# A change to a kernel

A Trainium2 kernel in raw Bass. Each change is traced through the code before it is run; then its result is given, and at the end why.

## The inputs

From the reference program:

~~~python
D_MODEL = 1024
BATCH = 1
SEQ = 512
DEPTH = 2
ATT_WIDTH = D_MODEL // 2
ATT_DIM = 64
ATT_HEADS = ATT_WIDTH // ATT_DIM
ATT_KV_HEADS = 2
KV_WIDTH = ATT_KV_HEADS * ATT_DIM
ROPE_DIM = ATT_DIM // 4
ROPE_THETA = 500000.0
CMP_BLOCK = 32
CMP_STRIDE = 16
SEL_BLOCK = 64
SEL_TOPK = 16
WINDOW = 512
Q_BLOCK = 128
FORCE_BONUS = 1.0e4
M_WIDTH = D_MODEL - ATT_WIDTH
M_HEADS = 4
M_DIM = M_WIDTH // M_HEADS
M_CHUNK = 64
M_CONV = 4
D_FF = ((8 * D_MODEL // 3 + 127) // 128) * 128
FFN_CONV = 3
RMS_EPS = 1e-6
IN_SIZES = (ATT_WIDTH, KV_WIDTH, KV_WIDTH, KV_WIDTH, KV_WIDTH, KV_WIDTH, KV_WIDTH,
            3 * ATT_HEADS, 2 * M_WIDTH, M_WIDTH, 2 * M_HEADS, M_WIDTH)
IN_COLS = sum(IN_SIZES)
kernel_name = 'hybrid_nsa_mlstm_convffn_adaln'
_drawn_inputs = setup_inputs
def setup_inputs(seed: int = 0) -> dict:
    key = jax.random.key(seed)
    ks = jax.random.split(key, 24)
    n = jax.random.normal
    L_ = DEPTH
    x = n(ks[0], (BATCH, SEQ, D_MODEL), jnp.float32)
    c = n(ks[1], (BATCH, D_MODEL), jnp.float32)
    offset = jax.random.randint(ks[2], (BATCH, 1), 0, 4096, dtype=jnp.int32)
    positions = offset + jnp.arange(SEQ, dtype=jnp.int32)[None, :]
    f_bias = jnp.linspace(3.0, 6.0, M_HEADS, dtype=jnp.float32)[None, :] + 0.1 * n(ks[3], (L_, M_HEADS))
    i_bias = 0.1 * n(ks[4], (L_, M_HEADS))
    return {
        'x': x,
        'c': c,
        'positions': positions,
        'norm1_g': 1.0 + 0.05 * n(ks[5], (L_, D_MODEL)),
        'norm2_g': 1.0 + 0.05 * n(ks[6], (L_, D_MODEL)),
        'ada_w': n(ks[7], (L_, D_MODEL, 6 * D_MODEL)) * (0.5 * D_MODEL ** -0.5),
        'ada_b': 0.02 * n(ks[8], (L_, 6 * D_MODEL)),
        'w_in': n(ks[9], (L_, D_MODEL, IN_COLS)) * D_MODEL ** -0.5,
        'cmp_pos': 0.1 * n(ks[10], (L_, 2, CMP_BLOCK, ATT_DIM)),
        'cmp_w1': n(ks[11], (L_, 2, CMP_BLOCK * ATT_DIM, ATT_DIM)) * (CMP_BLOCK * ATT_DIM) ** -0.5,
        'cmp_w2': n(ks[12], (L_, 2, ATT_DIM, ATT_DIM)) * ATT_DIM ** -0.5,
        'att_norm_g': 1.0 + 0.05 * n(ks[13], (L_, ATT_WIDTH)),
        'm_conv_w': n(ks[14], (L_, M_CONV, 2 * M_WIDTH)) * M_CONV ** -0.5,
        'm_conv_b': 0.02 * n(ks[15], (L_, 2 * M_WIDTH)),
        'm_gate_b': jnp.concatenate([i_bias, f_bias], axis=-1),
        'm_norm_g': 1.0 + 0.05 * n(ks[16], (L_, M_WIDTH)),
        'w_out': n(ks[17], (L_, D_MODEL, D_MODEL)) * D_MODEL ** -0.5,
        'ffn_up': n(ks[18], (L_, D_MODEL, 2 * D_FF)) * D_MODEL ** -0.5,
        'ffn_conv_w': n(ks[19], (L_, FFN_CONV, D_FF)) * FFN_CONV ** -0.5,
        'ffn_conv_b': 0.02 * n(ks[20], (L_, D_FF)),
        'ffn_down': n(ks[21], (L_, D_FF, D_MODEL)) * D_FF ** -0.5,
        'final_g': 1.0 + 0.05 * n(ks[22], (D_MODEL,)),
    }
def setup_inputs(seed=0):
    import zlib
    import numpy as np
    out = dict(_drawn_inputs(seed))
    spreads = {}
    factors = {'norm2_g': 2.8, 'att_norm_g': 3.295, 'm_conv_b': 8.0, 'm_norm_g': 3.756, 'ffn_conv_b': 8.0}
    for name, (base, spread) in spreads.items():
        noise = np.random.default_rng([zlib.crc32(name.encode()), seed]).standard_normal(out[name].shape)
        drawn = base * np.exp(spread * noise) if base else spread * noise
        out[name] = __import__('jax').numpy.asarray(drawn.astype(out[name].dtype))
    for name, factor in factors.items():
        out[name] = (out[name] * factor).astype(out[name].dtype)
    return out
~~~

## The kernel

This version passes the check below. Parts that the changes do not touch are left out, as marked.

~~~python
from contextlib import ExitStack
import numpy as np
import concourse.bass as bass
from concourse import mybir
dt = mybir.dt
F32, F32R, BF16 = dt.float32, dt.float32r, dt.bfloat16
ALU = mybir.AluOpType
ACT = mybir.ActivationFunctionType
AX = mybir.AxisListType
P = 128
D = 1024
T = 512
L = 2
KD = D // P
TT = T // P
F = 2816
KF = F // P
NH, DH, NG = 8, 64, 2
R = NH // NG
MH, MD = 4, 128
MC, FC = 4, 3
HALF = 8
CB, CS = 32, 16
NC = (T - CB) // CS + 1
NCP = NC + 1
# ... lines 26 to 44 left out
LOW = 32
# ... lines 46 to 49 left out
BLOCKS = [(t, g) for t in range(TT) for g in range(NG)]
# ... lines 51 to 53 left out
FIRST = [STEPS.index((b, 0)) for b in range(NBLK)]
# ... lines 55 to 69 left out
    before = [v for v in range(u) if slot_of(v) == slot_of(u)]
    return before[-1] + 1 if before else max(v for v in range(UNITS) if slot_of(v) == slot_of(u)) - UNITS + 1
def build(nc, x, c, positions, norm1_g, norm2_g, ada_w, ada_b, w_in, cmp_pos, cmp_w1, cmp_w2,
# ... lines 73 to 75 left out
    with ctx:
# ... lines 77 to 80 left out
        def place(name, shape, dtype=F32, at=None):
            size = int(np.prod(shape[1:])) * (2 if dtype == BF16 else 4)
            if at is None:
                if size >= 4 * LINE:
                    cursor[0] = aligned(cursor[0])
                at = cursor[0]
                cursor[0] += (size + 31) // 32 * 32
            return nc.alloc_sbuf_tensor_at(name, shape, dtype, offset=at)
# ... lines 89 to 106 left out
        ident = place("ident", [P, P])
# ... lines 108 to 111 left out
        ones = place("ones", [P, P])
# ... lines 113 to 123 left out
        cmask = place("cmask", [P, TT, NCP])
        branch = place("branch", [P, 2])
        own = place("own", [P, R])
        gate_b = place("gate_b", [MH, L, 2])
# ... lines 128 to 137 left out
            def place(self, name, shape, dtype=F32):
                size = (int(np.prod(shape[1:])) * 4 + 31) // 32 * 32
                if size >= LINE:
                    self.at = aligned(self.at)
                t = place(name, shape, dtype, at=self.at)
                self.at += size
                assert self.at <= self.stop, (name, self.at - self.stop)
                return t
# ... lines 146 to 151 left out
        v_sw = mix.place("v_sw", [P, TT, 2, NG, DH + 1])
        v_m = mix.place("v_m", [P, TT, MH, MD + 1])
        mixt_at = mix.at
        mixt = mix.place("mixt", [P, TT, D])
        a_mix = place("a_mix", [P, 2, SLOT], at=mixt_at)
        a_slot = [a_raw[:, 0, :], a_raw[:, 1, :], a_mix[:, 0, :], a_mix[:, 1, :]]
# ... lines 158 to 164 stand in the diff
        qe = place("qe", [P, 2, R, P], F32R, at=late + 4096)
        rt = place("rt", [P, 2, 14, 2 * TT, HALF], at=late)
        pT = place("pT", [P, TT, 2, P], at=late)
        gif = mix.place("gif", [P, TT, NGATE + 2 * MH])
        asum0 = place("asum0", [P, 2, T], at=mixt_at - 8256)
        a_mqk = place("a_mqk", [P, 2, SLOT], at=mqk_at)
# ... lines 171 to 177 left out
        pos_i = place("pos_i", [P, TT], dt.int32, at=late + 4096)
        ang = place("ang", [P, TT, HALF], at=late + 4096 + 64)
        angn = place("angn", [P, TT, HALF], at=late + 4096 + 64 + 128)
        posf = place("posf", [P, TT], at=late + 4096 + 64 + 256)
# ... lines 182 to 196 stand in the diff
        coef = att.place("coef", [P, 2, R])
        acol = att.place("acol", [P, 2, TT, MH])
        den = att.place("den", [P, 2, 2])
        ssq = att.place("ssq", [P, TT, NH + MH])
        ssq2 = att.place("ssq2", [P, TT, NH + MH])
        sqj = att.place("sqj", [P, MD])
# ... lines 203 to 206 left out
        bank = [psum[:, i, :] for i in range(8)]
# ... lines 208 to 215 left out
        s_cw = sem("s_cw")
# ... lines 217 to 232 left out
        s_ift, s_ib, s_ln, s_rows, s_col, s_acol = (sem(n) for n in
                                                    ("s_ift", "s_ib", "s_ln", "s_rows", "s_col", "s_acol"))
        s_tp, s_thi, s_tev = sem("s_tp"), sem("s_thi"), sem("s_tev")
        s_hid, s_hids, s_cmp, s_cmpev = sem("s_hid"), sem("s_hids"), sem("s_cmp"), sem("s_cmpev")
# ... lines 237 to 258 left out
        def block_q(tile, b):
            t, gr = BLOCKS[b]
            return tile[:, gr * R:(gr + 1) * R, t * P:(t + 1) * P]
# ... lines 262 to 297 left out
        def _(sp):
            for t in range(TT):
                sp.dma_start(xtok[:, t, :], x[0, t * P:(t + 1) * P, :]).then_inc(s_x, 16)
            sp.dma_start(gate_b[:], m_gate_b.rearrange("l (t h) -> h l t", t=2),
                         allow_slow_non_contiguous=True).then_inc(s_pos, 16)
            for i in (2, 3, 0, 1, 4, 5, 6, 7):
                sp.dma_start(a_early[i].rearrange("p (k n) -> p k n", k=KD // 2),
                             ada_w.rearrange("l (k p) n -> l p k n", p=P)
                             [0, :, i % 2 * 4:i % 2 * 4 + 4, i // 2 * T:(i // 2 + 1) * T]).then_inc(s_e[i], 16)
            def load(l, u, parts):
                parts = list(parts)
                sp.wait_ge(s_used, l * UNITS + slot_need(u) + CREDIT)
                for dst, src in parts:
                    sp.dma_start(dst, src).then_inc(s_w[slot_of(u)], 16)
            def slot(u, k, n):
                return w_raw[:, slot_of(u), 0:k * n].rearrange("p (k n) -> p k n", k=k)
            def load_rows(l, u, w, col, n):
                half = (u % 2) * 4
                src = w.rearrange("l (k p) n -> l p k n", p=P)
                for i in range(2):
                    yield (slot(u, 4, n)[:, 2 * i:2 * i + 2, :],
                           src[l, :, half + 2 * i:half + 2 * i + 2, col:col + n])
# ... lines 320 to 327 left out
            def load_ada(j):
                sp.wait_ge(s_aused, EARLY)
                sp.dma_start(a_slot[j % ARING].rearrange("p (k n) -> p k n", k=KD // 2), ada_rows(0, j))\
                    .then_inc(s_a[j % ARING], 16)
            def load_out(j):
                i = j - AIN
                if i < 2:
                    sp.wait_ge(s_ST, NZ)
                elif i == 2:
                    sp.wait_ge(s_asq, NBLK)
                elif i < 5:
                    sp.wait_ge(s_mS, MH * TT)
                else:
                    sp.wait_ge(s_aused, j - 5 + 1)
                sp.dma_start(a_out[i % 5].rearrange("p (k n) -> p k n", k=KD // 2), ada_rows(0, j))\
                    .then_inc(s_e[i], 16)
            def load_next(n):
                l, j = divmod(AOUT + n, AUNITS)
                for i in range(2):
                    if n == 0:
                        sp.wait_ge(s_mixm, MH)
                    else:
                        sp.wait_ge(s_nused, 2 * (n - 1) + i + 1)
                    sp.dma_start(a_half[i].rearrange("p (k n) -> p k n", k=2), ada_rows(l, j)[:, 2 * i:2 * i + 2, :])\
                        .then_inc(s_n[i], 16)
            def load_w_in(l, u):
                if u < 4:
                    load(l, u, load_rows(l, u, w_in, (u // 2) * 512, 512))
                elif u < 6:
                    half = (u % 2) * 4
                    src = w_in.rearrange("l (k p) n -> l p k n", p=P)
                    dst = slot(u, 4, 288)
                    load(l, u, [(dst[:, :, 0:280], src[l, :, half:half + 4, 1024:1304]),
                                (dst[:, :, 280:288], src[l, :, half:half + 4, C_IF:C_IF + 8])])
# ... lines 362 to 369 left out
                            (dst[:, :, P:2 * P], src[l, :, :, F + j * P:F + (j + 1) * P])])
            for l in range(L):
                for u in range(RAW):
                    load_w_in(l, u)
# ... lines 374 to 386 stand in the diff
                            load_out(j)
                    load(l, u, load_cols(l, u, w_out, (u - U_OUT) * 256, 0, KD))
                    if l == 0 and u == U_OUT + 3:
                        for j in range(AIN + 6, AOUT):
# ... lines 391 to 404 left out
            for c8 in range(KD):
                sp.wait_ge(s_yev, c8 + 1)
                sp.dma_start(out[0].rearrange("(t p) n -> p t n", p=P)[:, :, c8 * P:(c8 + 1) * P],
                             otok[:, :, c8 * P:(c8 + 1) * P]).then_inc(s_out, 16)
            sp.wait_ge(s_out, 16 * KD)
        @block.gpsimd
        def _(pool):
            g = nc.gpsimd
            g.memset(ident[:], 0.0)
# ... lines 414 to 416 left out
            g.memset(ones[:], 1.0)
# ... lines 418 to 420 left out
            for m in (ident, identb):
# ... lines 422 to 427 left out
            g.affine_select(out=cmask[:], in_=cmask[:], compare_op=ALU.is_ge, fill=NEG, base=-(CB - 1),
                            pattern=[[P, TT], [-CS, NCP]], channel_multiplier=1)
            pool.drain().then_inc(s_const, 1)
            pool.drain().then_inc(s_flo, CREDIT)
            def low(l, u):
                pool.wait_ge(s_hi, l * UNITS + u + 1)
                g.tensor_tensor(w_lo[:, slot_of(u), :], w_raw[:, slot_of(u), :],
                                w_hi[:, u % HI, :].bitcast(F32), ALU.subtract).then_inc(s_lo, 1)
            def low_by_quarters(l, u):
                pool.wait_ge(s_hi, l * UNITS + u + 1)
                for i in range(4):
                    at = slice(i * T, (i + 1) * T)
                    last = g.tensor_tensor(w_lo[:, slot_of(u), at], w_raw[:, slot_of(u), at],
                                           w_hi[:, u % HI, at].bitcast(F32), ALU.subtract)
# ... lines 442 to 444 left out
            def low_part(l, u, n):
                pool.wait_ge(s_hi, l * UNITS + u + 1)
                g.tensor_tensor(w_lo[:, slot_of(u), 0:n], w_raw[:, slot_of(u), 0:n],
                                w_hi[:, u % HI, 0:n].bitcast(F32), ALU.subtract).then_inc(s_lo, 1)
            def square(first, norm, c8):
# ... lines 450 to 453 left out
                else:
                    g.tensor_tensor(sq[:], xT[:, c8, :], xT[:, c8, :], ALU.mult)
                    pool.drain()
                    g.tensor_tensor(hm[:, 2, :], hm[:, 2, :], sq[:], ALU.add)
# ... lines 458 to 462 left out
            for l in range(L):
# ... lines 464 to 475 left out
                for b in range(2, NBLK):
                    g.tensor_tensor(block_q(qm, b), block_q(qk, b).bitcast(F32),
                                    ones[:, 0:1].unsqueeze(2).broadcast_to([P, R, P]), ALU.mult).then_inc(s_qm, 1)
# ... lines 479 to 519 left out
        def _(act):
# ... lines 521 to 547 left out
            def high(l, u, n=SLOT):
# ... lines 549 to 553 left out
                s.activation(w_hi[:, u % HI, 0:n], w_raw[:, r, 0:n], ACT.Copy).then_inc(s_hi, 1)
# ... lines 555 to 561 left out
            def norm_root(norm):
                act.wait_ge(s_ms, norm)
                s.activation(root[:], ms[:], ACT.Sqrt, bias=eps[:, 0:1], scale=1.0 / D).then_inc(s_rt, 1)
            def norm_high(chunks, shift, l, u):
                for c8 in range(KD):
# ... lines 567 to 569 left out
                    s.activation(h_hi[:, c8, :], hm[:, c8 % 3, :], ACT.Identity,
                                 bias=mod[:, shift + c8:shift + c8 + 1]).then_inc(s_hhi, 1)
# ... lines 572 to 577 left out
            s.activation(root[:], ms[:], ACT.Sqrt, bias=eps[:, 0:1], scale=1.0 / D).then_inc(s_rt, 1)
            act.wait_ge(s_pall, 1)
            s.activation(cact[:], par_all[:].rearrange("p a b -> p (a b)")[:, CROW:CROW + KD], ACT.Silu)\
                .then_inc(s_cact, 1)
            for c8 in range(KD):
                act.wait_ge(s_xT, c8 + 1)
                s.activation(xT[:, c8, :], bank[c8 % 6], ACT.Copy).then_inc(s_xu, 1)
            rope_tables()
            high(0, 0)
            for l in range(L):
# ... lines 588 to 590 left out
                def conv_first(c8):
                    s.activation(mqk[:, c8, :], bank[c8 % 4], ACT.Identity, bias=par[:, MB + c8:MB + c8 + 1],
                                 scale=par[:, MW + 3 * KD + c8:MW + 3 * KD + c8 + 1]).then_inc(s_cv1, 1)
                def conv_silu(c8):
                    act.wait_ge(s_cv2, l * 2 * MH + c8 + 1)
                    s.activation(mqk[:, c8, :], mqk[:, c8, :], ACT.Silu).then_inc(s_cv3, 1)
                def high_of(j, scale):
                    act.wait_ge(s_tp, l * NJ + (j - J_K + 4 if j >= J_K else j + 8) + 1)
                    b = T_BANK[(j - J_K + 4 if j >= J_K else j + 8) % 4]
                    s.activation(qk[:, j, :], bank[b], ACT.Copy, scale=scale).then_inc(s_thi, 1)
# ... lines 601 to 605 left out
                def max_rows(b):
# ... lines 607 to 609 left out
                    rows = bank[4 + b if b < 2 else 2 * (FIRST[b] % 2)][DH:DH + 2 * R, 0:P]
                    for h in range(R):
                        last = s.activation(low_q(b)[DH:DH + 2 * R, h, :], rows, ACT.Copy,
                                            scale=own[DH:DH + 2 * R, h:h + 1])
                    last.then_inc(s_nrow, 1)
                for u in range(U_OUT):
# ... lines 616 to 622 left out
                    if u == U_MV + 1:
                        for t in range(TT):
                            projected(act, l, 3, t)
                            s.activation(v_m[:, t, :, 0:MD], bank[t].rearrange("p (h d) -> p h d", h=MH), ACT.Copy)\
# ... lines 627 to 629 left out
                    if u == 1:
                        for t in range(TT):
                            projected(act, l, 0, t)
                            s.activation(tok[:, 0:NH, t, :].rearrange("p h (s d) -> p h s d", s=2),
                                         bank[t].rearrange("p (h s d) -> p h s d", h=NH, s=1)
                                         .broadcast_to([P, NH, 2, DH]), ACT.Copy).then_inc(s_qev, 1)
                    if u == U_OUT - 1:
                        for b in range(2):
                            s.activation(low_q(b), block_q(qk, b).bitcast(F32), ACT.Copy)
# ... lines 639 to 641 left out
                    if u >= U_MQK:
                        unit_used(act, l, u)
                        for c8 in (2 * (u - U_MQK), 2 * (u - U_MQK) + 1):
                            conv_first(c8)
                            if c8 >= MH:
# ... lines 647 to 665 stand in the diff
                for z, (b, kb) in enumerate(STEPS):
                    if z == 13:
                        for c8 in range(2, 2 * MH):
                            conv_silu(c8)
                    if z == 15:
                        high(l, U_OUT + 1)
                    act.wait_ge(s_ST, l * NZ + z + 1)
                    if z >= 2:
                        act.wait_ge(s_PV, l * NZ + z - 1)
                    s.activation(pt[:, z % 2], psum[:, 2 * (z % 2):2 * (z % 2) + 2, :], ACT.Exp).then_inc(s_exp, 1)
                    if z + 2 < NZ and STEPS[z + 2][1] == 0:
# ... lines 677 to 685 stand in the diff
                    s.activation(h_hi[:, c8, :], bank[c8 % 4], ACT.Copy,
                                 scale=par[:, MG + c8:MG + c8 + 1]).then_inc(s_mhi, 1)
                for h in range(MH + 1):
                    if h < MH:
                        for j in range(TT):
# ... lines 691 to 695 left out
                            s.activation(mw[:, z % 3, 0:n], mix_pair(z)[1][:, 0:n], ACT.Exp,
                                         bias=acol[:, 0, j, h:h + 1]).then_inc(s_mW, 1)
                    if h == 1:
                        act.wait_ge(s_asq, l * NBLK + NBLK)
                        s.activation(ssq2[:, :, 0:NH], ssq[:, :, 0:NH], ACT.Sqrt, bias=eps[:, 0:1],
                                     scale=1.0 / DH).then_inc(s_rt2, 1)
# ... lines 702 to 711 left out
                s.activation(ssq2[:, :, NH:], ssq[:, :, NH:], ACT.Sqrt, bias=eps[:, 0:1], scale=1.0 / MD)\
# ... lines 713 to 721 left out
                def hidden_step(l, f):
                    unit_used(act, l, U_UP + f)
                    a_ps = pair(f % 3)[0]
                    s.activation(fy[:, f % 2, :], a_ps, ACT.Identity, bias=par[:, FB + f:FB + f + 1],
                                 scale=par[:, FW + 2 * KF + f:FW + 2 * KF + f + 1]).then_inc(s_y1, 1)
                    act.wait_ge(s_y2, l * KF + f + 1)
                    s.activation(fy[:, f % 2, :], fy[:, f % 2, :], ACT.Silu).then_inc(s_z, 1)
                    act.wait_ge(s_fv, l * KF + f + 1 + CREDIT)
                    s.activation(hid_hi[:, f, :], ft[:, f % 2, :], ACT.Copy).then_inc(s_fhi, 1)
# ... lines 731 to 740 left out
            for c8 in range(KD):
                act.wait_ge(s_yT, c8 + 1)
                s.activation(otok[:, :, c8 * P:(c8 + 1) * P],
                             bank[c8 % 4].rearrange("p (t n) -> p t n", t=TT), ACT.Copy).then_inc(s_yev, 1)
        @block.vector
        def _(dve):
# ... lines 747 to 785 left out
            def rstd(n):
                if n:
                    dve.wait_ge(s_ss, n)
                    v.tensor_reduce(out=ms[:], in_=bank[7][:, 0:3 * TT].rearrange("p (s t) -> p t s", t=TT),
                                    axis=AX.X, op=ALU.add).then_inc(s_ms, 1)
# ... lines 791 to 793 left out
                v.tensor_tensor(diag[:], ident[:].unsqueeze(1).broadcast_to([P, TT, P]),
                                ms[:].unsqueeze(2).broadcast_to([P, TT, P]), ALU.mult).then_inc(s_dg, 1)
            def norm(l, n, chunks, which):
# ... lines 797 to 800 left out
                for c8 in range(KD + 1):
# ... lines 802 to 807 left out
                    if c8 >= 1:
                        b = c8 - 1
                        dve.wait_ge(s_hhi, chunks + b + 1)
                        v.scalar_tensor_tensor(out=h_lo[:, b, :], in0=hm[:, b % 3, :],
                                               scalar=mod[:, shift + b:shift + b + 1],
                                               in1=h_hi[:, b, :].bitcast(F32),
                                               op0=ALU.add, op1=ALU.subtract).then_inc(s_hlo, 1)
            def x_update(l, gate, before=None):
                for q in range(4):
# ... lines 817 to 822 left out
                    for e in range(2):
# ... lines 824 to 827 left out
                        v.scalar_tensor_tensor(out=xT[:, c8, :], in0=ps, scalar=mod[:, gate + c8:gate + c8 + 1],
                                               in1=xT[:, c8, :], op0=ALU.mult, op1=ALU.add).then_inc(s_xu, 1)
            def early(j):
                cols, acc = a_early[j].rearrange("p (k n) -> p k n", k=KD // 2), bank[2]
# ... lines 832 to 845 left out
            def ada(unit):
                g, half = divmod(unit, 2)
# ... lines 848 to 858 left out
                cols, acc = src.rearrange("p (k n) -> p k n", k=KD // 2), bank[7]
# ... lines 860 to 884 left out
            def modulation(n, c0, c1):
                dve.wait_ge(s_ag, n)
                v.tensor_tensor(mod[:, c0:c1], bank[6][:, c0:c1], par[:, AB + c0:AB + c1], ALU.add)
                dve.drain()
                if c0 < 16 <= c1:
                    v.scalar_tensor_tensor(out=am[:, 0, :], in0=mod[:, 8:16], scalar=1.0, in1=par[:, N1:N1 + KD],
                                           op0=ALU.add, op1=ALU.mult)
                if c0 < 40 <= c1:
                    v.scalar_tensor_tensor(out=am[:, 1, :], in0=mod[:, 32:40], scalar=1.0, in1=par[:, N2:N2 + KD],
                                           op0=ALU.add, op1=ALU.mult)
# ... lines 895 to 906 left out
            for l in range(L):
# ... lines 908 to 912 left out
                def doubled(j, t, src):
                    return v.tensor_copy(tok[:, j:j + NG, t, :].rearrange("p g (s d) -> p g s d", s=2),
                                         src.rearrange("p (g s d) -> p g s d", g=NG, s=1)
                                         .broadcast_to([P, NG, 2, DH]))
                for unit in range(EARLY, AIN) if l == 0 else ():
                    ada(unit)
                for i in range(TT, 3 * TT):
# ... lines 920 to 922 left out
                    if group == 1:
# ... lines 924 to 926 left out
                        last = v.tensor_copy(v_sw[:, t, 0, :, 0:DH],
                                             ps[:, 384:512].rearrange("p (g d) -> p g d", g=NG))
                    else:
                        doubled(J_K + 2, t, ps[:, 0:128])
                        v.tensor_copy(v_sw[:, t, 1, :, 0:DH], ps[:, 128:256].rearrange("p (g d) -> p g d", g=NG))
# ... lines 932 to 938 left out
                cosb, sinb = (m[:].rearrange("p t s d -> p (t s) d").unsqueeze(1)
                              .broadcast_to([P, 14, 2 * TT, HALF]) for m in (cos, sin))
# ... lines 941 to 946 left out
                v.tensor_tensor(x1, x1, rt[:, 1], ALU.subtract)
                v.tensor_tensor(x2, x2, rt[:, 0], ALU.add)
                dve.drain().then_inc(s_rope, 1)
                if l == 0:
# ... lines 951 to 965 stand in the diff
                    for half in range(2):
                        p0, p1 = half * DH, (half + 1) * DH
                        src = bank[T_BANK[n]][p0:p1, :].rearrange("p (n c s) -> p n c s", s=2, c=CS // 2)
                        for ab in range(2):
                            col = CP + n // 2 * CS + ab * (CS // 2)
                            last = v.tensor_tensor(
                                xab[p0:p1, n, ab, :].rearrange("p (n c) -> p n c", c=CS // 2), src[:, :, :, half],
                                par[p0:p1, col:col + CS // 2].unsqueeze(1).broadcast_to([DH, NCP, CS // 2]),
                                ALU.add)
                    last.then_inc(s_tev, 1)
                for n in range(4):
                    dve.wait_ge(s_thi, l * (NJ - 4) + n + 1)
                    v.tensor_tensor(qk[0:DH, J_X + n, :], bank[T_BANK[n]][0:DH, :], qk[0:DH, J_K + n, :].bitcast(F32),
                                    ALU.subtract)
                    br = n // NG
                    v.tensor_copy(qk[DH:P, J_X + n, :], branch[DH:P, br:br + 1].broadcast_to([DH, T]))\
                        .then_inc(s_tev, 1)
                for h in range(NH):
                    dve.wait_ge(s_thi, l * (NJ - 4) + 4 + h + 1)
                    low = qk[DH:P, h, :]
                    v.scalar_tensor_tensor(out=low, in0=bank[T_BANK[h % 4]][DH:P, :], scalar=DH ** -0.5,
                                           in1=low.bitcast(F32), op0=ALU.mult, op1=ALU.subtract).then_inc(s_tev, 1)
                def conv_tap(c0, k):
                    sh = MC - 1 - k
                    for c8 in (c0, c0 + 1):
# ... lines 991 to 994 left out
                        last = v.scalar_tensor_tensor(
                            out=mqk[:, c8, sh:T], in0=(bank[c8 % 4] if c0 < MH else craw[c8 - MH])[:, 0:T - sh],
                            scalar=par[:, MW + k * KD + c8:MW + k * KD + c8 + 1], in1=mqk[:, c8, sh:T],
                            op0=ALU.mult, op1=ALU.add)
# ... lines 999 to 1007 left out
                v.tensor_copy(kcmp[:].rearrange("p g n -> p (g n)"), bank[5][:, 0:NG * NCP])
                for r in range(R):
                    last = v.tensor_copy(vcmp[r * NCP:(r + 1) * NCP, :, r, :],
                                         bank[5][r * NCP:(r + 1) * NCP, 64:64 + NG * DH]
                                         .rearrange("p (g d) -> p g d", g=NG))
                last.then_inc(s_cmpev, 1)
                for t in range(TT):
                    dve.wait_ge(s_cS, l * TT + t + 1)
                    v.tensor_tensor(csc[:, t], bank[4 + t][:, 0:NH * NCP].rearrange("p (h n) -> p h n", h=NH),
                                    cmask[:, t, :].unsqueeze(1).broadcast_to([P, NH, NCP]), ALU.add)
# ... lines 1018 to 1022 left out
                for t in range(TT):
                    v.tensor_tensor(csc[:, t], csc[:, t], cmx[:, t, :].unsqueeze(2).broadcast_to([P, NH, NCP]),
                                    ALU.subtract).then_inc(s_csub, 1)
                conv_rest(2)
                dve.wait_ge(s_cexp, l * TT + TT)
                v.tensor_reduce(out=csum[:], in_=csc[:], axis=AX.X, op=ALU.add)
# ... lines 1029 to 1041 left out
                for t in range(TT):
                    dve.wait_ge(s_cO, l * TT + t + 1)
                    v.tensor_tensor(mixt[:, t, 0:T].rearrange("p (h d) -> p h d", h=NH),
                                    bank[C_BANK[t]].rearrange("p (h d) -> p h d", h=NH),
                                    csum[:, t, :].unsqueeze(2).broadcast_to([P, NH, DH]), ALU.mult)\
                        .then_inc(s_cev, 1)
# ... lines 1048 to 1065 stand in the diff
                    b, h = MAXES[m]
                    t, gr = BLOCKS[b]
                    n = (t + 1) * P
                    for i, e in enumerate(max_events(m)):
                        dve.wait_ge(s_S, l * NE + e + 1)
# ... lines 1071 to 1078 left out
                def gated(b):
                    t, gr = BLOCKS[b]
# ... lines 1081 to 1084 left out
                    v.tensor_tensor(coef[:], coef[:],
                                    gates[:, t, gr * R:(gr + 1) * R, 1:3].rearrange("p h b -> p b h"), ALU.mult)
# ... lines 1087 to 1089 left out
                    v.tensor_tensor(t12[:, b % 2], ps[:, :, :, 0:DH],
                                    coef[:].unsqueeze(3).broadcast_to([P, 2, R, DH]), ALU.mult)\
                        .then_inc(s_gated, 1)
                def squares(b):
                    t, gr = BLOCKS[b]
                    dve.wait_ge(s_comb, l * NBLK + b + 1)
                    v.tensor_reduce(out=ssq[:, t, gr * R:(gr + 1) * R], in_=sqb[:], axis=AX.X, op=ALU.add)\
                        .then_inc(s_asq, 1)
                for z, (b, kb) in enumerate(STEPS):
# ... lines 1099 to 1110 left out
                def mixer_low(c8):
                    dve.wait_ge(s_mhi, l * KD + c8 + 1)
                    v.scalar_tensor_tensor(out=h_lo[:, c8, :], in0=bank[c8 % 4],
                                           scalar=par[:, MG + c8:MG + c8 + 1], in1=h_hi[:, c8, :].bitcast(F32),
                                           op0=ALU.mult, op1=ALU.subtract).then_inc(s_mlo, 1)
                def head_out(h):
                    for e in range(2):
                        dve.wait_ge(s_mO, l * 8 + 2 * h + e + 1)
                        ps = bank[6 + e][:, 0:2 * (MD + 1)].rearrange("p (t d) -> p t d", t=2)
                        v.scalar_tensor_tensor(out=den[:, e, :], in0=ps[:, :, MD], scalar=-1.0,
                                               in1=acol[:, 1, 2 * e:2 * e + 2, h], op0=ALU.mult, op1=ALU.max)
# ... lines 1122 to 1174 left out
                def hidden_step(l, f):
# ... lines 1176 to 1182 left out
                    v.scalar_tensor_tensor(out=y[:, 2:T], in0=a_ps[:, 0:T - 2],
                                           scalar=par[:, FW + f:FW + f + 1], in1=y[:, 2:T],
                                           op0=ALU.mult, op1=ALU.add).then_inc(s_y2, 1)
# ... lines 1186 to 1211 left out
        def _(pe):
# ... lines 1213 to 1248 left out
            def spread(n):
                pe.wait_ge(s_dg, n + 1)
                m(bank[7], ones[:], diag[:].rearrange("p t q -> p (t q)"), start=True, stop=True).then_inc(s_rb, 1)
# ... lines 1252 to 1348 left out
            for l in range(L):
# ... lines 1350 to 1358 left out
                def transpose_chunk(n):
# ... lines 1360 to 1368 left out
                    for t in range(TT):
                        last = nc.tensor.transpose(bank[T_BANK[n % 4]][:, t * P:(t + 1) * P], tok[:, j, t, :],
                                                   ident[:])
                    last.then_inc(s_tp, 1)
                def gate_rows():
                    pe.wait_ge(s_pev, l * 2 * TT + 2 * TT)
                    for i, b in enumerate((5, 7)):
                        for t in range(TT):
# ... lines 1377 to 1400 stand in the diff
                    if t == 0:
                        pe.wait_ge(s_cmpev, l + 1)
                    for h in range(NH):
                        last = m(bank[4 + t][:, h * NCP:(h + 1) * NCP], qk[:, h, t * P:(t + 1) * P].bitcast(F32),
                                 kcmp[:, h // R, :], start=True, stop=True)
                    last.then_inc(s_cS, 1)
                def compressed_transposes(t):
                    pe.wait_ge(s_cexp, l * TT + TT)
                    for g in range(NG):
                        at = (t % 2) * 256 + g * P
                        last = nc.tensor.transpose(bank[4 + t // 2][:, at:at + P],
                                                   csc[:, t, g * R:(g + 1) * R, :].rearrange("p r n -> p (r n)"),
                                                   ident[:])
                    last.then_inc(s_cT, 1)
                def compressed_outputs(t):
                    pe.wait_ge(s_cTev, l * 2 + (2 if t >= 2 else t // 2 + 1))
                    for g in range(NG):
                        last = m(bank[C_BANK[t]][:, g * R * DH:(g + 1) * R * DH], pT[:, t, g, :],
                                 vcmp[:, g].rearrange("p r d -> p (r d)"), start=True, stop=True)
                    last.then_inc(s_cO, 1)
# ... lines 1421 to 1430 stand in the diff
                    t, gr = BLOCKS[b]
                    keys, q = (t + 1) * P, qk[:, gr * R + h, t * P:(t + 1) * P]
                    for i, e in enumerate(max_events(n)):
                        if e < 2:
# ... lines 1435 to 1437 left out
                        if n < WHOLE:
                            ps = bank[6 + e % 2][:, 0:2 * keys].rearrange("p (b n) -> p b n", b=2)
                            m(ps, q, qk[:, J_K + gr:J_K + gr + 3:2, 0:keys], start=True, stop=False)
                            last = m(ps[:, :, t * P:keys], identb[:], tri[:].unsqueeze(1).broadcast_to([P, 2, P]),
                                     start=False, stop=True)
                        else:
                            ps = bank[6 + e % 2]
                            m(ps[:, 0:keys], q, qk[:, J_K + 2 * i + gr, 0:keys], start=True, stop=False)
                            last = m(ps[:, t * P:keys], identb[:], tri[:], start=False, stop=True)
                        last.then_inc(s_S, 1)
                def max_rows(b):
                    pe.wait_ge(s_nm, l * NE + max_events(R * b + R - 1)[-1] + 1)
                    m(bank[4 + b if b < 2 else 2 * (FIRST[b] % 2)][DH:DH + 2 * R, 0:P], nmx[:, b, :], ident[:],
# ... lines 1451 to 1457 left out
                    for n in range(5 + 3 * kk, min(8 + 3 * kk, NJ)):
                        transpose_chunk(n)
                def beside_mqk(i, kk):
                    if i == 0:
# ... lines 1462 to 1469 stand in the diff
                            compressed()
                        if kk >= 4:
                            compressed_scores(kk - 4)
                    elif i == 2:
# ... lines 1474 to 1498 left out
                def key_scores(z):
                    b, kb = STEPS[z]
                    t, gr = BLOCKS[b]
# ... lines 1502 to 1510 left out
                    for br in range(2):
                        ps = bank[2 * (z % 2) + br].rearrange("p (h q) -> p h q", h=R)
                        m(ps, qk[:, J_K + 2 * br + gr, keys], block_q(qk, b), start=True, stop=False)
                        last = m(ps, qk[:, J_X + 2 * br + gr, keys], low_q(b), start=False, stop=kb < t)
                        if kb == t:
                            last = m(ps, identb[:], triT[:].unsqueeze(1).broadcast_to([P, R, P]),
                                     start=False, stop=True)
                    last.then_inc(s_ST, 1)
                def values(z):
                    b, kb = STEPS[z]
                    t, gr = BLOCKS[b]
                    if kb == 0 and b:
                        pe.wait_ge(s_gated, l * NBLK + b)
                    for br in range(2):
                        for h in range(R):
                            last = m(bank[4 + br][:, h * (DH + 1):(h + 1) * (DH + 1)],
                                     pt[:, z % 2, br, h * P:(h + 1) * P], v_sw[:, kb, br, gr, :],
                                     start=(kb == 0 and h == 0), stop=(kb == t), skip_group_check=True)
                    last.then_inc(s_PV, 1)
                def sources(z):
                    h, j = z // TT, z % TT
                    n = (TT - j) * P
                    if z == 0:
                        pe.wait_ge(s_cv3, l * 2 * MH + 2 * MH)
                        pe.wait_ge(s_acol, l + 1)
# ... lines 1536 to 1677 left out
~~~

## The check

Each version is built for the chip and then run in the instruction-level simulator with its race detector on. The run must end, and the outputs must be finite and agree with the reference within bounds. A version can fail by a data race, a semaphore race, a deadlock, NaN or inf, wrong values, a read of memory that it has not written, or a refusal by the build. The simulator fills memory that was never written with NaN and refuses most reads of bytes that still belong to an earlier tile.

## Change 1, to the kernel above

~~~diff
--- before.py
+++ after.py
@@ -158,7 +158,7 @@
         mqk_at = mix.at
         mqk = mix.place("mqk", [P, 2 * MH, T])
         xab = place("xab", [P, 4, 2, CS // 2 * NCP], at=mqk_at)
-        w1 = place("w1", [P, 2, CB // 2, DH], at=mqk_at + 8192)
+        w1 = place("w1", [P, CB // 2, 2, DH], at=mqk_at + 8192)
         arow = mix.place("arow", [P, T], F32R)
         late = mix.at
         pt = mix.place("pt", [P, 2, 2, T])
@@ -182,15 +182,16 @@
         invf = place("invf", [P, HALF], at=late + 4096 + 64 + 288)
         over = place("over", [P, TT, HALF], at=late + 4096 + 64 + 320)
         att = Region(ada_at, union)
-        ib, fb, fe, brow = (att.place(n, [MH, T]) for n in ("ib", "fb", "fe", "brow"))
-        mrow = fe
+        gates2 = att.place("gates2", [LOW + MH, T])
+        ib, mrow = gates2[0:MH, :], gates2[LOW:LOW + MH, :]
+        fb, fe, brow = (att.place(n, [MH, T])[:] for n in ("fb", "fe", "brow"))
         gat = att.place("gat", [P, TT, NGATE])
         csc = place("csc", [P, TT, NH, NCP], at=hm_at)
         hidk = att.place("hidk", [DH, NG, NCP])
-        hidv = att.place("hidv", [DH, NG, 4, NCP])
+        hidv = att.place("hidv", [P, NG, 4, NCP])
         kcmp = att.place("kcmp", [P, NG, NCP])
         vcmp = att.place("vcmp", [P, NG, R, DH])
-        w2 = att.place("w2", [DH, 2, DH])
+        w2 = att.place("w2", [P, DH])
         cmx = att.place("cmx", [P, TT, NH])
         csum = att.place("csum", [P, TT, NH])
         nmx = att.place("nmx", [P, NBLK, 2 * R])
@@ -374,13 +375,13 @@
                 for j in range(EARLY, AIN) if l == 0 else ():
                     load_ada(j)
                 for i in range(2):
-                    sp.dma_start(w1[:, i, :, :], cmp_w1.rearrange("l i (c p) j -> l p i c j", p=P)[l, :, i])\
+                    sp.dma_start(w1[:, :, i, :], cmp_w1.rearrange("l i (c p) j -> l p i c j", p=P)[l, :, i])\
                         .then_inc(s_cw, 16)
                 for u in range(RAW, U_OUT):
                     load_w_in(l, u)
                     if u == 11:
                         sp.wait_ge(s_aused, AIN if l == 0 else 2 * AUNITS)
-                        sp.dma_start(w2[:], cmp_w2.rearrange("l i j d -> l j i d")[l]).then_inc(s_cw, 16)
+                        sp.dma_start(w2[:], cmp_w2.rearrange("l i j d -> l (i j) d")[l]).then_inc(s_cw, 16)
                 for u in range(U_OUT, U_UP):
                     if l == 0 and u == U_OUT + 3:
                         for j in range(AIN, AIN + 6):
@@ -647,19 +648,19 @@
                                 s.activation(craw[c8 - MH], bank[c8 % 4], ACT.Copy).then_inc(s_craw, 1)
                     if u == U_MQK:
                         act.wait_ge(s_hid, l + 1)
-                        hid_ps = bank[4][0:DH, 0:4 * NCP].rearrange("p (i g n) -> p i g n", i=2, g=NG)
-                        s.activation(hidk[:, :, 0:NC], hid_ps[:, 0, :, 0:NC], ACT.Silu)
+                        hid_ps = bank[4][:, 0:4 * NCP].rearrange("p (i g n) -> p i g n", i=2, g=NG)
+                        s.activation(hidk[:, :, 0:NC], hid_ps[0:DH, 0, :, 0:NC], ACT.Silu)
                         for gr in range(NG):
-                            last = s.activation(hidv[:, gr, :, 0:NC],
-                                                hid_ps[:, 1, gr:gr + 1, 0:NC].broadcast_to([DH, 4, NC]), ACT.Silu)
+                            last = s.activation(hidv[DH:P, gr, :, 0:NC],
+                                                hid_ps[DH:P, 1, gr:gr + 1, 0:NC].broadcast_to([DH, 4, NC]), ACT.Silu)
                         last.then_inc(s_hids, 1)
                     if u == U_MQK + 1:
                         for c8 in (0, 1):
                             conv_silu(c8)
                         act.wait_ge(s_ib, l + 1)
-                        s.activation(fe[:], fe[:], ACT.Exp, scale=-1.0)
+                        s.activation(fe, fe, ACT.Exp, scale=-1.0)
                         act.drain()
-                        s.activation(fe[:], fe[:], ACT.Ln, bias=ones[0:MH, 0:1]).then_inc(s_ln, 1)
+                        s.activation(fe, fe, ACT.Ln, bias=ones[0:MH, 0:1]).then_inc(s_ln, 1)
                         for t in range(TT):
                             act.wait_ge(s_csub, l * TT + t + 1)
                             s.activation(csc[:, t], csc[:, t], ACT.Exp).then_inc(s_cexp, 1)
@@ -677,9 +678,9 @@
                         max_rows(STEPS[z + 2][0])
                     if z == NZ - 2:
                         act.wait_ge(s_col, l + 1)
-                        cols = bank[6][:, 0:2 * TT * MH].rearrange("p (i t h) -> p i t h", i=2, t=TT)
-                        s.activation(acol[:, 0], cols[:, 0], ACT.Copy)
-                        s.activation(acol[:, 1], cols[:, 1], ACT.Exp, scale=-1.0).then_inc(s_acol, 1)
+                        cols = bank[6][:, 0:TT * (LOW + MH)].rearrange("p (t h) -> p t h", t=TT)
+                        s.activation(acol[:, 0], cols[:, :, 0:MH], ACT.Copy)
+                        s.activation(acol[:, 1], cols[:, :, LOW:LOW + MH], ACT.Exp, scale=-1.0).then_inc(s_acol, 1)
                         act.drain()
                 def mixer_high(c8):
                     act.wait_ge(s_mT, l * KD + c8 + 1)
@@ -951,15 +952,16 @@
                     modulation(AIN // 2, 16, 24)
                 v.memset(hidk[:], 0.0)
                 v.memset(arow[:].bitcast(F32), 0.0)
-                v.memset(hidv[:], 0.0)
+                v.memset(gates2[:], 0.0)
+                v.memset(hidv[DH:P], 0.0)
                 v.memset(vcmp[:], 0.0)
                 dve.wait_ge(s_ift, l + 1)
-                v.tensor_scalar(ib[:], bank[5][0:MH, :], gate_b[:, bass.ds(l, 1), 0:1].rearrange("h a b -> h (a b)"),
+                v.tensor_scalar(ib, bank[5][0:MH, :], gate_b[:, bass.ds(l, 1), 0:1].rearrange("h a b -> h (a b)"),
                                 None, ALU.add)
-                v.tensor_scalar(fb[:], bank[7][0:MH, :], gate_b[:, bass.ds(l, 1), 1:2].rearrange("h a b -> h (a b)"),
+                v.tensor_scalar(fb, bank[7][0:MH, :], gate_b[:, bass.ds(l, 1), 1:2].rearrange("h a b -> h (a b)"),
                                 None, ALU.add)
                 dve.drain()
-                v.scalar_tensor_tensor(out=fe[:], in0=fb[:], scalar=-1.0, in1=fb[:], op0=ALU.mult, op1=ALU.max)
+                v.scalar_tensor_tensor(out=fe, in0=fb, scalar=-1.0, in1=fb, op0=ALU.mult, op1=ALU.max)
                 dve.drain().then_inc(s_ib, 1)
                 for n in range(4):
                     dve.wait_ge(s_tp, l * NJ + n + 1)
@@ -1048,18 +1050,18 @@
                 def gate_scan():
                     dve.wait_ge(s_ln, l + 1)
                     one = ones[0:MH, 0:1].broadcast_to([MH, T])
-                    v.scalar_tensor_tensor(out=fb[:], in0=fb[:], scalar=0.0, in1=fe[:], op0=ALU.min, op1=ALU.subtract)
+                    v.scalar_tensor_tensor(out=fb, in0=fb, scalar=0.0, in1=fe, op0=ALU.min, op1=ALU.subtract)
                     dve.drain()
-                    v.tensor_tensor_scan(brow[:], one, fb[:], 0.0, ALU.mult, ALU.add)
+                    v.tensor_tensor_scan(brow, one, fb, 0.0, ALU.mult, ALU.add)
                     dve.drain()
-                    v.tensor_tensor(ib[:], ib[:], brow[:], ALU.subtract)
+                    v.tensor_tensor(ib, ib, brow, ALU.subtract)
                     dve.drain()
-                    v.tensor_tensor_scan(fb[:], one, ib[:], -3.0e38, ALU.mult, ALU.max)
+                    v.tensor_tensor_scan(fb, one, ib, -3.0e38, ALU.mult, ALU.max)
                     dve.drain()
-                    v.tensor_tensor(mrow[:], brow[:], fb[:], ALU.add)
-                    v.tensor_scalar(arow[0:MH, :], fb[:], -1.0, None, ALU.mult)
+                    v.tensor_tensor(mrow, brow, fb, ALU.add)
+                    v.tensor_scalar(arow[0:MH, :], fb, -1.0, None, ALU.mult)
                     dve.drain()
-                    v.scalar_tensor_tensor(out=arow[LOW:LOW + MH, :], in0=fb[:], scalar=-1.0,
+                    v.scalar_tensor_tensor(out=arow[LOW:LOW + MH, :], in0=fb, scalar=-1.0,
                                            in1=arow[0:MH, :].bitcast(F32), op0=ALU.mult, op1=ALU.subtract)
                     dve.drain().then_inc(s_rows, 1)
                 def maxima(m):
@@ -1377,24 +1379,22 @@
                             last = nc.tensor.transpose(bank[b][0:MH, t * P:(t + 1) * P],
                                                        gif[:, t, NGATE + i * MH:NGATE + (i + 1) * MH], ident[:])
                     last.then_inc(s_ift, 1)
-                def compress(i):
+                def compress():
                     for c16 in range(CB // 2):
                         ab, cc = c16 // (CS // 2), c16 % (CS // 2)
-                        x4 = xab[:, NG * i:NG * (i + 1), ab, :].rearrange("p g (n c) -> p g n c", c=CS // 2)
-                        at = i * NG * NCP
-                        last = m(bank[4][0:DH, at:at + NG * NCP].rearrange("p (g n) -> p g n", g=NG)[:, :, 0:NC],
-                                 w1[:, i, c16, :], x4[:, :, ab:ab + NC, cc],
+                        x4 = xab[:, :, ab, :].rearrange("p g (n c) -> p g n c", c=CS // 2)
+                        last = m(bank[4][:, 0:4 * NCP].rearrange("p (g n) -> p g n", g=4)[:, :, 0:NC],
+                                 w1[:, c16].rearrange("p i d -> p (i d)"), x4[:, :, ab:ab + NC, cc],
                                  start=(c16 == 0), stop=(c16 == CB // 2 - 1))
-                    if i == 1:
-                        last.then_inc(s_hid, 1)
+                    last.then_inc(s_hid, 1)
                 def compressed():
                     pe.wait_ge(s_hids, l + 1)
                     for g in range(NG):
-                        m(bank[5][:, 64 + g * DH:64 + (g + 1) * DH], hidv[:, g].rearrange("p r n -> p (r n)"),
-                          w2[:, 1, :], start=True, stop=True)
+                        m(bank[5][:, 64 + g * DH:64 + (g + 1) * DH], hidv[DH:P, g].rearrange("p r n -> p (r n)"),
+                          w2[DH:P, :], start=True, stop=True)
                     for g in range(NG):
                         for half in range(2):
-                            last = m(bank[5][half * DH:(half + 1) * DH, g * NCP:(g + 1) * NCP], w2[:, 0, :],
+                            last = m(bank[5][half * DH:(half + 1) * DH, g * NCP:(g + 1) * NCP], w2[0:DH, :],
                                      hidk[:, g, :], start=True, stop=True)
                     last.then_inc(s_cmp, 1)
                 def compressed_scores(t):
@@ -1421,10 +1421,9 @@
                 def gate_columns():
                     pe.wait_ge(s_rows, l + 1)
                     pe.wait_ge(s_nm, l * NE + NE)
-                    for i, rows in enumerate((ib, mrow)):
-                        for t in range(TT):
-                            last = m(bank[6][:, i * 16 + t * MH:i * 16 + (t + 1) * MH],
-                                     rows[:, t * P:(t + 1) * P], ident[0:MH, 0:MH], start=True, stop=True)
+                    for t in range(TT):
+                        last = m(bank[6][:, t * (LOW + MH):(t + 1) * (LOW + MH)], gates2[:, t * P:(t + 1) * P],
+                                 ident[0:LOW + MH, 0:LOW + MH], start=True, stop=True)
                     last.then_inc(s_col, 1)
                 def maxima(n):
                     b, h = MAXES[n]
@@ -1462,8 +1461,8 @@
                         if kk == 0:
                             pe.wait_ge(s_cw, l * 48 + 48)
                             pe.wait_ge(s_tev, l * NJ + NJ - 3)
-                        if kk in (0, 3):
-                            compress(kk // 3)
+                        if kk == 0:
+                            compress()
                     elif i == 1:
                         if kk == 3:
                             pe.wait_ge(s_tev, l * NJ + NJ)
~~~

### Trace

1. The hunks, in order.
   - `w1` becomes `[P, CB//2, 2, DH]`: same 8192 bytes at `mqk_at + 8192`.
   - `gates2 [36, T]` holds `ib` in rows 0–3 and `mrow` in rows 32–35. `fb, fe, brow` become APs. `hidv` gets 128 partitions; `w2` becomes `[P, DH]`.
   - The SP loads of `w1` and `w2` change shape; `s_cw` still rises three times by 16.
   - ACT reads `hid_ps` from all 128 rows of bank 4; values come from rows 64–127. `fe` loses `[:]`.
   - `cols` in bank 6 becomes `[P, 4, 36]`.
   - DVE adds `v.memset(gates2[:], 0.0)` and clears only `hidv[DH:P]`.
   - `gate_scan` has edited names; `mrow` is now at partition 32.
   - PE `compress` is merged; `compressed` uses `w2` halves; `gate_columns` issues four matmuls instead of eight.
   - `compress()` is called at `kk == 0` only.

2. Space in `att`. Before, four `[4, 512]` rows took 4 × 2048 = 8192 bytes. Now `gates2` plus three rows take the same 8192. `hidv` costs the same per partition. `w2` falls from 512 to 256 bytes. Later tensors start at or below their old places, since `aligned` is monotone, so the region assertion cannot newly fail.

3. Is each `w1` element where the matmul expects it? The DMA fills `w1[:, :, i, :]` (128 × 16 × 64) from `[l, :, i]`, also p, c, j. `w1[:, c16]` flattened gives 128 contiguous columns: 0–63 for i = 0, 64–127 for i = 1. The moving operand `xab[:, :, ab, :]` has four groups of n = 32, c = 8; `ab:ab+NC` reads 0–30 or 1–31. Output is 128 partitions × (4 × 31). At c16 = 0, ab = 0 and cc = 0; at 8, ab = 1 and cc = 0; at 15, ab = 1 and cc = 7. Row halves select i, and groups 0,1 are keys, 2,3 values, as in the old `NG * i` slices. The cross blocks are computed but never read. ACT reads `[0:DH, 0]` and `[DH:P, 1]`, the two correct diagonal blocks.

4. Does the earlier second half read `xab` too soon? Groups 2 and 3 are written by DVE in the first `for n in range(4)`, raising `s_tev` to 4. The sequence per layer is 4 + 4 + 8 = 16 = NJ. The wait for `l * NJ + NJ - 3` is 13 in layer 0, past all four. `s_cw` at 48 covers both `w1` loads and `w2`. Reading `w1` earlier also leaves more room before `conv_first` overwrites `mqk`.

5. Bank 4 is now written on rows 64–127 at `kk == 0` too. The transposes fill whole banks on all partitions, and the old `compress(0)` already took bank 4 behind the same wait; 13 evictions leave only chunks 13–15, on the three other `T_BANK` entries. The sixteen matmuls form one uninterrupted group: `start` on c16 = 0, accumulate until 15. The removed second group carried no wait, and `s_hid` still rises once a layer.

6. `w2` and `hidv`. Flattening `(i j)` puts i = 0 in rows 0–63 and i = 1 in 64–127. The values matmul contracts `hidv[DH:P]` with `w2[DH:P]`: both start at partition 64, K = 64. Keys use rows 0–63 on both sides. Column 31 of `hidv[DH:P]` is zero from the memset, columns 0–30 come from ACT; rows 0–63 have no printed reader. DVE's `s_ib` drain and later `s_tev` increments follow the memset, and PE's `s_hid` follows `s_tev`, so ACT's writes are ordered after it.

7. Do these matmuls collide in bank 5? The values run on array rows 64–127, then the keys on rows 0–63, into the same bank with no wait between. The Trainium skill's PSUM page says that different row tiles may not access one bank at the same time, and records collisions for two TensorE writes from different row tiles of one tiling mode. The columns are disjoint (64–191 against 0–63), but that does not remove a bank conflict. The values use 128 output columns and the keys 64, so the measured case is not exactly this one. The TensorE page says that matmuls start and end in program order, though tiles on distinct row groups may overlap. Whether the silicon or the check objects to it is not shown. It stays open as a risk.

8. `gates2` initialisation. K = 36 makes rows 4–31 part of the sum; NaN there would spread through 0 × NaN. The memset covers all 36 rows, then `ib` overwrites 0–3 and `mrow` 32–35, so every row is finite. The `ib` write follows the memset on the same engine without a drain. Between them stands `memset(hidv[DH:P])`, whose output starts in quadrant 2; under the Trainium skill's VectorE rule a change of output quadrant holds that instruction until all earlier ones finish. The write-after-write order closes there on the chip.

9. Could the memset strike bytes still in use? In layer 0, `modulation(AIN // 2, 16, 24)` waits for `s_ag` just before, after all early `ada` units. In layer 1, PE's layer-0 read of `gates2` precedes its `s_mO` increments, on which DVE waits in `head_out`. The layer-1 `ada` bookkeeping is in left-out lines.

10. `gate_scan`: `brow` and `fb` both start at partition 0, output `mrow` at 32. The existing `arow[LOW:LOW + MH]` write has the same legal geometry, and two inputs share a quadrant. Nothing still needs `fe` as `mrow`. A drain precedes `s_rows`, so PE sees both rows complete.

11. `gate_columns`: for t = 0 columns 0–35, t = 1 36–71, t = 3 108–143 of bank 6, inside 512. The identity is 36 × 36. ACT takes `0:4` and `32:36` of each t, giving `[P, 4, 4]` for both `acol` halves, with the old meaning. The wait for `s_nm` NE still frees the bank from maxima.

12. Weighing. Shapes, layouts, initialisation and counts close. The new access most in doubt is the change of row tile within bank 5 in `compressed`. A secondary doubt is the undrained `gates2` overwrite, which the held `hidv` memset orders. No printed line makes a failure certain; the forecast is a pass.

Verdict before the run: it passes the check (chance of passing: 75 in 100).

### Result

The version failed with a data race.

~~~text
RaceCondition: Single-core race (core 0)
WRITE(gates2_116) without proper synchronization with prior op WRITE(gates2_116) which is DVE instruction #134, but this WRITE is only synchronized with DVE instructions through #131.
Prior Instruction I-2837 : DVE Memset out=[dt.float32@gates2_116_set:[[512, 36], [1, 512]]] mode=Const constant=0 
Current Instruction I-2841 : DVE TensorScalarPtr wait:S[s_ift]>=1 out=[dt.float32@gates2_116_set:[[512, 4], [1, 512]]] in=[dt.float32@psum_set+2560:[[4096, 4], [1, 512]], dt.float32@gate_b_83_set:[[4, 4], [1, 1]]] op0=AluOpType.add reverse0=False op1=AluOpType.bypass reverse1=False apply_transpose=False is_tensor_scalar_addr=False is_scalar_tensor_tensor=False is_tensor_tensor_scan=False negate_second_output=False 
~~~

## Trying a fix

The message puts two DVE writes of `gates2` in conflict: the `Memset` over 36 partitions, DVE instruction #134, and the later `TensorScalarPtr` over 4 partitions, which is synchronized only through #131. They are `v.memset(gates2[:], 0.0)`, added by the change, and `v.tensor_scalar(ib, ...)`, whose output is now rows 0–3 of that tensor. Step 8 saw this pair but closed it by the held `hidv` memset; the check does not count that hold as synchronization. The wait on `s_ift` orders PE's transposes, not DVE's own memset. A DVE drain must stand between the writes. Clearing only rows 4–31 would need a start inside a quadrant; one drain after the memsets keeps the layout. The `mrow`, `hidv` and `vcmp` overwrites already come after the printed drains.

~~~diff
--- before.py
+++ after.py
@@ -956,4 +956,5 @@
                 v.memset(hidv[DH:P], 0.0)
                 v.memset(vcmp[:], 0.0)
+                dve.drain()
                 dve.wait_ge(s_ift, l + 1)
                 v.tensor_scalar(ib, bank[5][0:MH, :], gate_b[:, bass.ds(l, 1), 0:1].rearrange("h a b -> h (a b)"),
~~~

The drain completes the `gates2` memset, and the three beside it, before `ib` is written, in both layers. It raises no semaphore and takes no space, so counts and layout stay, and it waits only for DVE's own work, so it adds no cycle of waits. What the first stop may have hidden remains: the two row tiles in bank 5, and buffers in left-out lines that may share the region of `att`. A pass is likely. Chance of passing: 86 in 100.

The patched version passed the check.

The run confirms the cure: the drain is real order on the DVE queue and every hunk of the change stays, though the patched version was not run on a chip. The forecast's "the three beside it" is wrong: four other memsets stand there, of `hidk`, `arow`, `hidv` and `vcmp`. The drain also waits for those. Its "A DVE drain must stand between the writes" is too strict: a wait on a completion increment of the memset would order them too. By the hold that step 8 cites, the memset has finished by then even without the drain, so under that model the drain only makes explicit, for the check, an order that the chip already keeps. The pass does not settle the two row tiles in bank 5.

## Why change 1 failed

The deciding rule comes from the race detector's message: two overlapping writes of the Vector engine need explicit synchronization, and queue order is not enough. A wait on another engine's increment covers the engine's own earlier write only where that increment is itself ordered after the write's completion; by the message, the wait on `s_ift` does not cover this memset.

On a chip harm is unlikely (not run). By the skill's VectorE model, `v.memset(hidv[DH:P], 0.0)` starts its output in quadrant 2 after an output in quadrant 0, so it is held until every earlier Vector instruction has finished, `gates2` included. The checker does not credit that hold. In the passing kernel `ib` was a separate tensor with no memset, so the same `tensor_scalar` had no earlier write beside it.

The trace in hindsight. Step 8 met the pair and dismissed it: "The write-after-write order closes there on the chip." The hold rule it cites supports that about the chip, but the check runs a race detector, and nothing showed that the detector counts a quadrant hold as synchronization. Step 12 repeated the mistake by calling the doubt secondary. The printed code pointed the other way: dependent Vector steps are separated by `dve.drain()`, as between writing `fb` and reading it for `fe`, and throughout `gate_scan`.

Step 5's "the three other `T_BANK` entries" relies on unprinted values of `T_BANK`.

Step 7's concern, matmuls from different row tiles writing bank 5 without a wait, is also in the patched version. The simulator did not object, which settles nothing about the chip; whether the two overlap there was not run.

To carry over. When a tensor becomes a slice of a newly cleared buffer, check for a drain or completion wait between the memset and each later read or write of that slice, even on the same Vector queue; a hold that the chip's model grants need not satisfy the race detector.
